# A change to a kernel

A Trainium2 kernel in raw Bass. Each change is traced through the code before it is run; then its result is given, and at the end why.

## The inputs

From the reference program:

~~~python
D_MODEL = 1024
BATCH = 1
SEQ = 1024
DEPTH = 1
RET_HEADS = 4
RET_DK = 64
RET_DV = 128
RET_QK = RET_HEADS * RET_DK
RET_V = RET_HEADS * RET_DV
CHUNK = 128
FOX_HEADS = 8
FOX_DH = 64
FOX_W = FOX_HEADS * FOX_DH
Q_BLOCK = 128
D_FF = -(-8 * D_MODEL // (3 * 256)) * 256
ROPE_BASE = 10000.0
EPS = 1e-6
IN_SIZES = (RET_QK, RET_QK, RET_V, RET_V, FOX_W, FOX_W, FOX_W, FOX_HEADS, D_MODEL, D_MODEL)
IN_COLS = sum(IN_SIZES)
ROPE_THETA = 10000.0
RMS_EPS = 1e-6
NEG_INF = -1e30
MLA_HEADS = 8
MLA_Q_RANK = 256
MLA_KV_RANK = 128
MLA_NOPE_DIM = 64
MLA_ROPE_DIM = 32
MLA_V_DIM = 64
MLA_QK_DIM = MLA_NOPE_DIM + MLA_ROPE_DIM
MLA_WIDTH = MLA_HEADS * MLA_V_DIM
DIL_CONFIGS = ((128, 1), (512, 4), (2048, 16))
DIL_GROUPS = len(DIL_CONFIGS)
DIL_HEADS_PER_GROUP = 8
DIL_HEAD_DIM = 64
DIL_HEADS = DIL_GROUPS * DIL_HEADS_PER_GROUP
DIL_QKV_WIDTH = DIL_HEADS * DIL_HEAD_DIM
DIL_WIDTH = DIL_HEADS_PER_GROUP * DIL_HEAD_DIM
IN_WIDTH = sum(IN_SPLITS)
def setup_inputs(seed=0):
    out = dict(first_inputs(seed))
    for name, value in second_inputs(seed + 1).items():
        if name != "x":
            out[name + "_2"] = value
    return out
def setup_inputs(seed=0):
    import zlib
    import numpy as np
    out = dict(_drawn_inputs(seed))
    spreads = {}
    factors = {'g_mix': 3.223,
     'g_ret_norm': 8.0,
     'g_fox_q': 8.0,
     'g_fox_k': 8.0,
     'g_ffn': 4.223,
     'attn_norm_g_2': 8.0,
     'b_gate_2': 22.437,
     'mla_q_norm_g_2': 8.0,
     'mla_kv_norm_g_2': 8.0,
     'final_norm_g_2': 2.669}
    for name, (base, spread) in spreads.items():
        noise = np.random.default_rng([zlib.crc32(name.encode()), seed]).standard_normal(out[name].shape)
        drawn = base * np.exp(spread * noise) if base else spread * noise
        out[name] = __import__('jax').numpy.asarray(drawn.astype(out[name].dtype))
    for name, factor in factors.items():
        out[name] = (out[name] * factor).astype(out[name].dtype)
    return out
~~~

## The kernel

This version passes the check below. Parts that the changes do not touch are left out, as marked.

~~~python
from contextlib import ExitStack
import numpy as np
import concourse.bass as bass
from concourse import mybir
F32 = mybir.dt.float32
F32R = mybir.dt.float32r
I32 = mybir.dt.int32
ACT = mybir.ActivationFunctionType
ALU = mybir.AluOpType
AX = mybir.AxisListType.X
P = 128
S = 1024
D = 1024
NT = S // P
KT = D // P
HALF = 512
D_FF = 2816
FT = D_FF // P
# ... lines 19 to 36 left out
        at, n = CONST[name]
# ... lines 38 to 68 left out
def weight_units(w):
    units = []
    def unit(*blocks):
        a = np.concatenate(blocks, 1)
        units.append(np.pad(a, ((0, 0), (0, HALF - a.shape[1]))))
# ... lines 74 to 90 left out
    def merge(parts, halves):
        def product(part, c):
            a, c0, n = part
            for k in range(0, n, 4):
                unit(*[rows(a, k + j, c0 + P * c, P) for j in range(4)])
        gate0, heads0, gate1, heads1 = parts
        for _ in range(halves):
            product(gate0, 0)
        product(gate1, 0)
        for c in range(KT):
            for part in ((gate0, gate1) if c + 1 < KT else ()):
# ... lines 102 to 119 stand in the diff
    uq, ukv = w["w_uq_2"][0], w["w_ukv_2"][0]
# ... lines 121 to 123 left out
    for what in AHEAD:
        if what == "qk":
            latent_head(0)
        elif what in ("v0", "v1"):
# ... lines 128 to 135 left out
    for h in range(8):
        blocks = [np.concatenate([rows(w2, k, C2[n] + 512 * g + 64 * h, 64) for n in ("q", "k")], 1)
                  for g in range(3) for k in range(KT)]
        blocks += [rows(w2, k, (C2["z_mla"] if h < 4 else C2["z_dil"]) + P * (h % 4), P) for k in range(KT)]
# ... lines 140 to 150 stand in the diff
        self.pos = {s: k + 1 for k, s in enumerate(steps)}
        assert len(self.pos) == self.per, "a step's name is not unique"
    def start(self, eng):
        if self.loops:
            eng.sem_inc(self.sem, self.per)
    def at(self, step, i=0):
        return i * self.per + (self.pos[step] + self.per if self.loops else self.pos[step])
    def did(self, ins, step):
        assert self.steps[self.n % self.per] == step, (step, self.steps[self.n % self.per])
        self.n += 1
        ins.then_inc(self.sem, 1)
    def wait(self, eng, step, i=0):
        eng.wait_ge(self.sem, self.at(step, i))
    def wait_before(self, eng, step, i=0):
        eng.wait_ge(self.sem, self.at(step, i) - self.per)
def flat(*parts):
    out = []
    for x in parts:
        out += [x] if isinstance(x, str) else list(x)
    return out
def build_two_blocks(nc, x, g_mix, b_forget, g_ret, g_fq, g_fk, g_ffn, pos, g_attn, b_gate,
                     g_mq, g_mkv, g_final, consts, stream, out, stop=None, dbg=None):
    root = ExitStack()
    with root:
        def sb(name, shape, dt=F32, scope=root):
            return scope.enter_context(nc.sbuf_tensor(name, shape, dt))
        def sem(name):
            return root.enter_context(nc.semaphore(name))
        def scratch(name, shape):
            return nc.dram_tensor(name, shape, F32, kind="Internal").ap()
        x_rows = x.rearrange("a (t p) d -> p (a t) d", p=P)
        out_rows = out.rearrange("a (t p) d -> p (a t) d", p=P)
        x1_dram = scratch("x1_dram", [P, NT, D])
# ... lines 184 to 189 stand in the diff
        wl = sb("wl", [P, 2, HALF], F32R)
        zeros = sb("zeros", [P, 1])
        hth = sb("hth", [P, KT, S], F32R)
        htl = sb("htl", [P, KT, S], F32R)
# ... lines 194 to 200 left out
        raw_in = [sem("raw_in0"), sem("raw_in1")]
        zero_set = sem("zero_set")
        w_hi, w_split, begun = sem("w_hi"), sem("w_split"), sem("units_begun")
# ... lines 204 to 221 left out
        def gemm_tokens(pe, units, n, u0, bank_free, line, steps, xh=hth, xl=htl, ready=None, tiles=range(NT), after=None, between=None):
            last = units[-1][-1]
# ... lines 224 to 258 left out
        def gemm_features(pe, blocks, u0, bank_free, line):
# ... lines 260 to 274 left out
        def feature_step(pe, u, k, bank, line, step, halves=(0, 1)):
# ... lines 276 to 278 left out
            for half in halves:
                for q, (w, a) in enumerate(((wh, hth), (wl, hth), (wh, htl))):
                    ins = nc.tensor.matmul(ps[:, bank + half, :], w[:, j, c:c + P], a[:, k, HALF * half:HALF * half + HALF],
                                           start=k == 0 and q == 0, stop=k == KT - 1 and q == 2)
                    if k % 4 == 0 and half == 0 and q == 0:
                        ins.then_inc(begun, 1)
            if k == KT - 1 and 1 in halves:
                line.did(ins, step)
        def feature_block(pe, u, bank, line, step, after=None):
            for k in range(KT):
                feature_step(pe, u, k, bank, line, step)
# ... lines 290 to 297 stand in the diff
                self.junk = sb(name + "_junk", [P, 2, HALF], F32, scope)
# ... lines 299 to 301 left out
                self.loaded, self.gain_in = [sem(f"{name}_loaded{t}") for t in range(NT if source is not None else 0)], sem(name + "_gain_in")
                ts = range(NT)
# ... lines 304 to 309 stand in the diff
                self.act_order = [("root", t) for t in ts] if final else [("root", 0), ("root", 1)] + (
                    [step for t in ts for step in (("root", t + 2), ("hi", t))][:-3] + [("hi", NT - 2), ("hi", NT - 1)] if whole else
                    [("root", 2), ("hi", 0), ("root", 3), ("hi", 1), ("hi", 2), ("hi", 3),
                     ("root", 4), ("root", 5), ("hi", 4), ("root", 6), ("hi", 5), ("root", 7), ("hi", 6), ("hi", 7)])
# ... lines 314 to 320 stand in the diff
                self.stored = sem(name + "_stored")
            def load_tile(self, act, t):
                act.dma_start(self.X[:, t, :], self.source[:, t, :]).then_inc(self.loaded[t], 16)
            def load(self, act):
                act.dma_start(self.G[:], self.gain.partition_broadcast(P)).then_inc(self.gain_in, 16)
            def tile_loaded(self, act, c, t):
                act.wait_ge(self.loaded[t], 16)
            def bank(self, t, h):
                return (2 * t + h) % 8 if self.source is not None else 4 * (t // 4) + (2 * t + h) % 4
# ... lines 330 to 350 left out
            def act(self, act, tile_ready, store=None):
                a, v, p = self.a, self.v, self.p
                whole = self.source is not None
                def root(t):
# ... lines 355 to 361 left out
                for what, t in self.act_order:
# ... lines 363 to 365 left out
                    for h in range(2):
                        p.wait(act, f"tr{t}.{h}")
# ... lines 368 to 373 stand in the diff
                for t in range(NT):
                    self.v.wait(sp, f"xn{t}")
                    sp.wait_ge(self.halved, t + 1)
                    sp.dma_start(out_rows[:, t, :], self.X[:, t, :]).then_inc(self.stored, 16)
                sp.wait_ge(self.stored, 16 * NT)
# ... lines 379 to 391 left out
            def scaled(self, dve, t):
# ... lines 393 to 402 left out
                cols = slice(HALF if self.final else 0, D)
                to = self.X[:, t, cols] if self.final else self.XN[:, t % 2, :]
                v.did(nc.vector.scalar_tensor_tensor(to, self.X[:, t, cols], self.r[:, 1, t:t + 1], self.G[:, cols], ALU.mult, ALU.mult), f"xn{t}")
            def lows(self, dve, t):
                for h in range(2):
                    self.a.wait(dve, f"hi{t}.{h}")
                    to = slice(P * t, P * t + P)
                    self.v.did(nc.vector.tensor_tensor(
                        htl[:, 4 * h:4 * h + 4, to],
                        ps[:, self.bank(t, h), :].rearrange("p (k n) -> p k n", k=4),
                        hth[:, 4 * h:4 * h + 4, to], ALU.subtract), f"lo{t}.{h}")
            def dve(self, dve):
                for t in range(NT):
                    self.lows(dve, t)
                    self.scaled(dve, t + 2)
# ... lines 418 to 450 left out
            def transposes(self, pe, t, bank_free):
                self.v.wait(pe, f"xn{t}")
                for h in range(2):
                    if self.source is not None and t >= 4:
# ... lines 455 to 460 stand in the diff
                        ins = nc.tensor.transpose(ps[:, self.bank(t, h), P * k:P * k + P],
                                                  self.XN[:, t % 2, P * (4 * h + k):P * (4 * h + k) + P], ident[:])
                    self.p.did(ins, f"tr{t}.{h}")
            def pe(self, pe, bank_free):
                for t in range(NT):
# ... lines 466 to 471 stand in the diff
                self.Z = sb("ret_z", [P, NT, HALF], F32, scope)
# ... lines 473 to 495 left out
                last = NT - 1
# ... lines 497 to 736 left out
            def __init__(self, kt, at, mask=None):
                self.kt, self.at, self.mask = kt, at, mask
        class Unit:
            def __init__(self, hh, q0, width, tiles, maxima):
                self.hh, self.q0, self.width, self.tiles, self.maxima = hh, q0, width, tiles, maxima
        class Streamed:
            HEADS, PROJ, MAX, OUT, LEAD, RING = 8, 2, 4, 6, 1, 2
# ... lines 744 to 936 left out
        class Fox(Streamed):
            MX_AT, ROW_AT, NEWTON = ((-7, -6, -5, -4), (-1, -1, -1, 0)), (-2, 4), 3
            V_BANKS = (0, 1, 6, 7)
            STEPS = (2, 0, 1, 2, 2, 2, 2, 1, 1, 1, 2)
# ... lines 941 to 972 left out
            def unit(self, qb):
                tiles = [KeyTile(k, max(0, P * (k - 4 * qb)), self.causal_t[:] if k >= 4 * qb else None) for k in range(4 * qb + 4)]
                return Unit(0, HALF * qb, HALF, tiles, [(P * (4 * qb + t + 1), causal_r[:]) for t in range(4)])
# ... lines 976 to 1211 left out
                self.a = Line(sem(name + "_act"), ["g0", "g1"])
# ... lines 1213 to 1257 left out
                def low(k):
                    dve.wait_ge(self.ch, k + 1)
                    nc.vector.tensor_tensor(htl[:, k, :], self.M[:, k, :], hth[:, k, :], ALU.subtract).then_inc(self.cl, 1)
# ... lines 1261 to 1319 left out
            def __init__(self, scope, merge):
                self.m = merge
                self.R = sb("heads_raw", [P, 8, S], F32, scope)
                self.inn = [sem(f"heads_in{k}") for k in range(8)]
                self.hi, self.lo = sem("heads_hi"), sem("heads_lo")
# ... lines 1325 to 1330 left out
            def dve(self, dve):
                for k in range(8):
                    dve.wait_ge(self.hi, k + 1)
                    nc.vector.tensor_tensor(self.m.OTl[:, k, :], self.R[:, k, :], self.m.OTh[:, k, :], ALU.subtract).then_inc(self.lo, 1)
                dve.wait_ge(self.lo, 8)
# ... lines 1336 to 1344 left out
            def load(self, act, k):
                q = k % 4
                act.dma_start(self.R[:, q, :], heads_dram[2 + k // 4][k % 4]).then_inc(self.inn[q], 16)
                act.dma_start(self.Z[:, q, :], sz_dram[k]).then_inc(self.inn[q], 16)
# ... lines 1349 to 1361 left out
                def product(k):
                    q = k % 4
                    dve.wait_ge(self.inn[q], 32 * (k // 4) + 32)
                    nc.vector.tensor_tensor(self.R[:, q, :], self.R[:, q, :], self.Z[:, q, :], ALU.mult).then_inc(self.gated, 1)
# ... lines 1366 to 1373 left out
        class OutProjection:
            TRANSPOSES = {4: 0, 6: 1}
            def __init__(self, name, norm, merge, source):
                self.norm, self.merge, self.source = norm, merge, source
                self.loaded, self.stored = sem(name + "_loaded"), sem(name + "_stored")
                self.v = Line(sem(name + "_dve"), [f"x{c}.{t}" for c in range(2) for t in range(NT)])
                self.p = Line(sem(name + "_pe"), [f"g{c}.{t}" for c in range(2) for t in range(NT)])
            def act(self, act):
                self.merge.py.wait(act, "y1", KT - 1)
                act.dma_start(self.norm.X[:], self.source).then_inc(self.loaded, 16)
            def summed(self, act, c, t):
                self.v.wait(act, f"x{c}.{t}")
            def store(self, act, t):
                act.dma_start(x1_dram[:, t, :], self.norm.X[:, t, :]).then_inc(self.stored, 16)
# ... lines 1388 to 1397 left out
            def merged_out(self, pe, t):
                m = self.merge
                line, step = ((m.a, "g0"), (m.v, "m0"), (m.a, "g1"), (m.v, "m1"))[t // 2]
# ... lines 1401 to 1403 left out
            def pe(self, pe, u0):
# ... lines 1405 to 1407 left out
                for c in range(2):
                    gemm_tokens(pe, [[(k, 0)] for k in range(KT)], HALF, u0 + 8 * c,
                                (lambda t: self.merged_out(pe, t)) if c == 0 else (lambda t: self.v.wait(pe, f"x0.{t}")),
# ... lines 1411 to 1444 stand in the diff
                        u = 4 * half + 2 * w + k // 4
                        if k % 4 == 0:
                            use_unit(pe, u0 + u)
                        for q, (m, a) in enumerate(((wh, hth), (wl, hth), (wh, htl))):
                            ins = nc.tensor.matmul(ps[:, bank + half, :], m[:, u % 2, P * (k % 4):P * (k % 4) + P],
                                                   a[:, k, HALF * half:HALF * half + HALF], start=k == 0 and q == 0, stop=k == KT - 1 and q == 2)
                            if k % 4 == 0 and q == 0:
                                ins.then_inc(begun, 1)
                        if between:
                            between(KT * w + k)
                    if half:
                        self.p.did(ins, which)
            def pe(self, pe, u0, bank_free):
# ... lines 1458 to 1498 stand in the diff
                    rounded(1, i)
                    norm.first_squares(act, self.summed, (2 * i - 4, 2 * i - 3))
                with act.Fori(6, FT // 2) as i:
                    rounded(1, i)
            def summed(self, act, c, t):
                act.wait_ge(self.added, NT * c + t + 1)
            def store(self, act, t):
                act.dma_start(x1_dram[:, t, :], self.X[:, t, :]).then_inc(self.stored, 16)
            def split(self, dve, c, i, s):
# ... lines 1508 to 1518 stand in the diff
                        self.split(dve, c, i, 1)
                    if c == 0:
                        dve.wait_ge(self.hi, FT + 1)
                        nc.vector.tensor_tensor(self.fl[:, 0, :], self.ff.FF[:, 0, :], self.fh[:, 0, :], ALU.subtract).then_inc(self.lo, 1)
# ... lines 1523 to 1535 left out
            def pe(self, pe, u0, norm):
# ... lines 1537 to 1539 left out
                def product(s, t, begins):
# ... lines 1541 to 1549 left out
                    if s == 1:
                        ins.then_inc(self.full, 1)
                def step(i, s, c, first=False, final=False):
                    u = u0 + FT * c + 2 * i + s
                    pe.wait_ge(self.lo, FT * c + 2 * i + s + 1)
                    use_unit(pe, u)
# ... lines 1556 to 1564 stand in the diff
                            if t == 0 and q == 0:
                                ins.then_inc(begun, 1)
                            if t == 0 and q == 1:
                                ins.then_inc(self.kdone, 1)
                        if final:
                            ins.then_inc(self.full, 1)
# ... lines 1571 to 1585 left out
        def rope(dve, line, i, prefix, x1, x2, cos, sin, t1, t2, loops=True):
# ... lines 1587 to 1745 left out
        class Latents(Streamed):
            LEAD, RING, PROJ = 2, 3, 3
# ... lines 1748 to 1780 left out
            def bank(self, h, what):
                return self.PROJ if h else {"q0": 4, "k0": 5, "q1": 6, "k1": 7}[what]
# ... lines 1783 to 1999 left out
            def __init__(self, g, tiles, c0, c1, mask):
                self.g, self.tiles, self.c0, self.c1, self.mask = g, tiles, c0, c1, mask
        class Dilated:
            HEADS, SLOTS, RING, LEAD = 8, 10, (2, 3, 0), 2
# ... lines 2004 to 2126 left out
            def bank(self, g):
                return 2 * (g % 2)
# ... lines 2129 to 2291 left out
                def low(s, g):
                    low_queries(s, g)
                    low_keys(s, g)
# ... lines 2295 to 2483 left out
                def sums(s):
                    v.wait(pe, f"cmb{s}")
                    for c in range(8):
                        ins = nc.tensor.transpose(ps[:, self.sums_bank(s), c:c + 1], self.OS[64:65, P * c:P * c + P], ident[64:65, 64:65])
                    p.did(ins, f"lt{s}")
# ... lines 2489 to 2533 left out
        def scoped(make):
            with ExitStack() as scope:
                return make(scope)
        norm1 = scoped(lambda s: NormStage("norm1", s, g_mix[0], source=x_rows))
        ret = scoped(Retention)
        fox = scoped(Fox)
        merge1 = scoped(lambda s: Merge("merge1", s, (0, 1), None))
# ... lines 2541 to 2551 stand in the diff
            lat = Latent(cts)
# ... lines 2553 to 2556 left out
        with ExitStack() as s:
            s.enter_context(nc.sbuf_tensor("merge2_inputs", [P, 8 * S * 2], F32))
            gate2 = GateHeads(s, merge2)
        norm4 = scoped(lambda s: NormStage("norm4", s, g_final, final=True))
        out1 = OutProjection("out1", norm2, merge1, x_rows)
        out2 = OutProjection("out2", norm4, merge2, x1_dram)
        u = {}
        at = 0
# ... lines 2565 to 2572 left out
        def _(sp):
            norm1.load_tile(sp, 1)
            sp.dma_start(ident[:], const("ident")).then_inc(ident_in, 16)
# ... lines 2576 to 2585 stand in the diff
            nc.gpsimd.memset(zeros[:], 0.0).then_inc(zero_set, 1)
            pool.wait_ge(zero_set, 1)
            pool.sem_inc(w_split, 2)
            with pool.Fori(0, N_UNITS // 2) as j:
                for s in range(2):
                    pool.wait_ge(raw_in[s], 16 * j + 16)
# ... lines 2592 to 2597 left out
        def _(act):
# ... lines 2599 to 2615 left out
            out1.act(act)
# ... lines 2617 to 2625 stand in the diff
            act.wait_ge(down.stored, 16 * NT)
# ... lines 2627 to 2629 left out
            act.wait_ge(ahead.stored, 32)
# ... lines 2631 to 2639 left out
        def _(dve):
# ... lines 2641 to 2652 left out
            split1.dve(dve)
# ... lines 2654 to 2660 stand in the diff
            mla.dve(dve)
# ... lines 2662 to 2670 left out
        def _(pe):
# ... lines 2672 to 2713 left out
~~~

## The check

Each version is built for the chip and then run in the instruction-level simulator with its race detector on. The run must end, and the outputs must be finite and agree with the reference within bounds. A version can fail by a data race, a semaphore race, a deadlock, NaN or inf, wrong values, a read of memory that it has not written, or a refusal by the build. The simulator fills memory that was never written with NaN and refuses most reads of bytes that still belong to an earlier tile. The race detector takes semaphore waits and drains, with what follows from them, as order. Queue order serves between TensorE's matmuls and transposes, except in the row-tile case below; on another engine it does not order a compute instruction's write after an earlier compute instruction's read, whatever the distance. It also counts as data races, when nothing orders them, two engines on one PSUM bank and 32-partition quadrant, reads included; two matmuls from different row tiles of one tiling mode into one bank and quadrant; and two Pool instructions in which different Q7 cores both read or both write the same 16 partitions, the cores being counted from each operand's start partition. A wait on an engine's compute instruction covers its earlier compute instructions. Most reads of SBUF or PSUM bytes last written under another tensor's name are refused, padding included.

## Change 1, to the kernel above

~~~diff
--- before.py
+++ after.py
@@ -102,18 +102,19 @@
                 product(part, c + 1)
             for part in (heads0, heads1):
                 product(part, c)
-    def plain(a, kts):
+    def plain(a, ks):
         for c in range(0, a.shape[1], HALF):
-            for k in range(kts):
+            for k in ks:
                 unit(rows(a, k, c, HALF))
     merge([(w1, C1["a_r"], 8), (w["w_ret_o"][0], 0, 4), (w1, C1["a_f"], 8), (w["w_fox_o"][0], 0, 4)], 1)
-    plain(w["w_out"][0], KT)
-    for c in range(FT):
+    plain(w["w_out"][0], range(KT))
+    def gate_and_up(c):
         blocks = [rows(w[n][0], k, P * c, P) for n in ("w_gate", "w_up") for k in range(KT)]
-        for half in range(2 if c == 0 else 1):
-            for b in range(0, 16, 4):
-                unit(*blocks[b:b + 4])
-    plain(w["w_down"][0], FT)
+        for b in range(0, 16, 4):
+            unit(*blocks[b:b + 4])
+    for c in (0, 0, 1):
+        gate_and_up(c)
+    plain(w["w_down"][0], FF_ORDER)
     for half in range(2):
         for k in range(KT):
             unit(rows(w2, k, C2["lat"], LAT))
@@ -140,11 +141,16 @@
         for b in range(0, len(blocks), 4):
             unit(*blocks[b:b + 4])
     merge([(w2, C2["g_mla"], 8), (w["w_o_mla_2"][0], 0, 4), (w2, C2["g_dil"], 8), (w["w_o_dil_2"][0], 0, 4)], 2)
-    plain(w["w_out_2"][0], KT)
+    plain(w["w_out_2"][0], range(KT))
+    for c in range(FT - PAIRED, FT):
+        gate_and_up(c)
     return np.stack(units)
+PAIRED = 20
+FF_ORDER = [FT - 2, FT - 1] + list(range(FT - 2))
 AHEAD = [0, 1, 2, 3, 4, 5, "v0", 6, 7, "v1", 8, 9, "qk", 10, 11, 12, 13, 14, 15]
-U_A, U_FOX, U_MERGE, U_OUT, U_UP, U_DOWN, U_LAT, U_MLA, U_DIL = 24, 28, 48, 16, 92, 44, 16, len(AHEAD) + 7, 80
+U_A, U_FOX, U_MERGE, U_OUT, U_UP, U_DOWN, U_LAT, U_MLA, U_DIL = 24, 28, 48, 16, 12, 44, 16, len(AHEAD) + 7, 80
 N_UNITS = U_A + U_FOX + 2 * U_MERGE + 2 + 2 * U_OUT + U_UP + U_DOWN + U_LAT + U_MLA + U_DIL
+N_ALL = N_UNITS + 4 * PAIRED
 class Line:
     def __init__(self, sem, steps, loops=False):
         self.sem, self.steps, self.per, self.loops, self.n = sem, steps, len(steps), loops, 0
@@ -184,6 +190,7 @@
         heads_dram = scratch("heads_dram", [4, 4, P, S])
         sz_dram = scratch("sz_dram", [8, P, S])
         vd_dram = scratch("vd_dram", [3, S, HALF])
+        ff_dram = scratch("ff_dram", [FT, P, S])
         ps = root.enter_context(nc.psum_tensor("ps", [P, 8, HALF], F32))
         raw = sb("raw", [P, 2, HALF])
         wh = sb("wh", [P, 2, HALF], F32R)
@@ -290,8 +297,8 @@
                 if after:
                     after(k)
         class NormStage:
-            def __init__(self, name, scope, gain, final=False, X=None, source=None):
-                self.gain, self.final, self.source = gain, final, source
+            def __init__(self, name, scope, gain, final=False, X=None, source=None, keeps=False):
+                self.gain, self.final, self.source, self.keeps = gain, final, source, keeps
                 self.X = sb(name + "_x", [P, NT, D], F32, scope) if X is None else X
                 self.G = sb(name + "_g", [P, D], F32, scope)
                 self.XN = sb(name + "_xn", [P, 2, D], F32, scope)
@@ -304,6 +311,7 @@
                 root = lambda t: [f"sq1.{t}", f"rt{t}"] if t < NT else []
                 scale = lambda t: [f"rec{t}", f"xn{t}"] if t < NT else []
                 two = lambda w, t: [f"{w}{t}.{h}" for h in range(2)]
+                highs = lambda t: flat(*[[f"hi{t}.{h}"] + [f"full{t}.{h}"] * (keeps and t >= 4) for h in range(2)])
                 whole = source is not None
                 first = ["warm"] if whole else [f"sq0.{t}" for t in ts] + ["warm"]
                 base = [] if whole else ["base"]
@@ -314,7 +322,7 @@
                 self.act_order = [step for step in self.act_order if step[1] < NT]
                 lows = (0, "s2", 1, "s3", 2, 3, "s4", "s5", 4, "s6", 5, "s7", 6, 7) if not whole else flat(*[[str(t), f"s{t + 2}"] for t in ts])
                 chain = [scale(int(x[1:])) if str(x)[0] == "s" else two("lo", int(x)) for x in lows]
-                self.a = Line(sem(name + "_act"), flat(first, *[root(t) if what == "root" else two("hi", t) for what, t in self.act_order]))
+                self.a = Line(sem(name + "_act"), flat(first, *[root(t) if what == "root" else highs(t) for what, t in self.act_order]))
                 self.v = Line(sem(name + "_dve"), flat(base, [f"xg{t}" for t in ts], *map(scale, ts)) if final else flat(base, scale(0), scale(1), *chain))
                 self.halved = sem(name + "_halved")
                 self.p = Line(sem(name + "_pe"), flat(*[two("tr", t) for t in ts]))
@@ -368,6 +376,10 @@
                         a.did(nc.scalar.activation(
                             hth[:, 4 * h:4 * h + 4, P * t:P * t + P],
                             ps[:, self.bank(t, h), :].rearrange("p (k n) -> p k n", k=4), ACT.Copy), f"hi{t}.{h}")
+                        if self.keeps and t >= 4:
+                            a.did(nc.scalar.activation(
+                                self.full[h][:, :, P * (t - 4):P * (t - 4) + P],
+                                ps[:, self.bank(t, h), :].rearrange("p (k n) -> p k n", k=4), ACT.Copy), f"full{t}.{h}")
                     if store:
                         store(act, t)
             def store_out(self, sp):
@@ -455,6 +467,8 @@
                         self.v.wait(pe, f"lo{t - 4}.{h}")
                     elif self.source is None and t % 4 >= 2:
                         self.v.wait(pe, f"lo{t - 2}.{h}")
+                        if self.keeps and t >= 6:
+                            self.a.wait(pe, f"full{t - 2}.{h}")
                     else:
                         bank_free(self.bank(t, h))
                     for k in range(4):
@@ -466,6 +480,8 @@
                     self.transposes(pe, t, bank_free)
             def ready(self, pe, half):
                 self.v.wait(pe, f"lo{4 * half + 3}.1")
+                if self.keeps and half:
+                    self.a.wait(pe, "full7.1")
         class Retention:
             LEAD = 2
             def __init__(self, scope):
@@ -1411,34 +1427,221 @@
                                 self.p, [f"g{c}.{t}" for t in range(NT)], ready=lambda k: pe.wait_ge(self.merge.cl, k + 1),
                                 between=between if c else None)
         class FeedForward:
+            ORDER = ("g1a", "s2x2", "s1x1", "s3x3", "g2c", "s4d", "u2x4")
+            BANK = dict(g1a=0, s2x2=1, s1x1=2, s3x3=1, g2c=0, s4d=2, u2x4=1)
+            RAW = dict(g1a=0, g2c=1, u2x4=3)
+            SUM = dict(s1x1=0, s2x2=1, s3x3=2, s4d=3)
             def __init__(self, scope, norm):
                 self.norm = norm
                 self.FF = sb("ff", [P, FT, S], F32, scope)
+                self.a, self.v, self.p = (Line(sem("up_" + e), steps) for e, steps in (("act", self.act_steps()), ("dve", self.dve_steps()), ("pe", self.pe_steps())))
+                self.raw_in = [sem("up_raw_in0"), sem("up_raw_in1")]
+                self.staged_out = [sem("up_staged_out0"), sem("up_staged_out1")]
+                self.back = [sem(f"up_back{n}") for n in range(len(self.BACK))]
+            BACK = ((2, 8), (8, 12), (12, 15), (15, 18), (18, FT))
+            def place(self, scope):
+                self.W = sb("up_raw", [P, 2, 4, HALF], F32, scope)
+                self.sums = sb("up_sums", [P, 4, HALF], F32, scope)
+                self.Wh = sb("up_wh", [P, 7, HALF], F32R, scope)
+                self.Wl = sb("up_wl", [P, 7, HALF], F32R, scope)
+                self.Xh = {x: sb(f"up_{x}h", [P, 4, HALF], F32R, scope) for x in ("x1", "x2", "x3")}
+                with ExitStack() as over:
+                    self.fx1, self.fx2, self.fx3 = (sb("up_" + x, [P, 4, HALF], F32, over)[:] for x in ("x1", "x2", "x3"))
+                self.Xl = {x: sb(f"up_{x}l", [P, 4, HALF], F32R, scope) for x in ("x1", "x2", "x3")}
+                with ExitStack() as over:
+                    self.c1, self.u, self.up2, self.gate2, self.sg1, self.up1 = (
+                        sb("up_" + n, [P, HALF], F32, over) for n in ("c1", "u", "up2", "gate2", "sg1", "up1"))
                 with ExitStack() as over:
                     self.g = sb("ff_gate", [P, 2, HALF * 2], F32, over)
-                self.a = Line(sem("up_act"), ["s0", "s1"], loops=True)
-                self.v = Line(sem("up_dve"), ["m0", "m1"], loops=True)
-                self.p = Line(sem("up_pe"), ["g0", "u0", "g1", "u1"], loops=True)
-            def act(self, act):
-                self.a.start(act)
-                with act.Fori(0, FT // 2) as i:
-                    for j in range(2):
-                        self.p.wait(act, f"g{j}", i)
-                        self.v.wait_before(act, f"m{j}", i)
-                        self.a.did(nc.scalar.activation(self.g[:, j, :], ps[:, 4 * j:4 * j + 2, :].rearrange("p a b -> p (a b)"), ACT.Silu), f"s{j}")
-            def dve(self, dve, in_last):
-                def product(i, j, to):
-                    self.a.wait(dve, f"s{j}", i)
-                    self.p.wait(dve, f"u{j}", i)
-                    self.v.did(nc.vector.tensor_tensor(to, self.g[:, j, :], ps[:, 4 * j + 2:4 * j + 4, :].rearrange("p a b -> p (a b)"), ALU.mult), f"m{j}")
-                self.v.start(dve)
-                last = FT // 2 - 1
-                with dve.Fori(0, last) as i:
-                    for j in range(2):
-                        product(i, j, self.FF[:, bass.ds(2 * i + j, 1), :].rearrange("p a b -> p (a b)"))
-                product(last, 0, self.FF[:, 2 * last, :])
-                in_last(dve)
-                product(last, 1, self.FF[:, 2 * last + 1, :])
+                    self.fx4 = sb("up_x4", [P, 4, HALF], F32, over)
+                k1, k2, t1, t2 = slice(0, 4), slice(4, 8), slice(0, HALF), slice(HALF, S)
+                self.Xh |= dict(a=hth[:, k1, t1], b=hth[:, k1, t2], c=hth[:, k2, t1], d=hth[:, k2, t2], x4=hth[:, k1, t2])
+                self.Xl |= dict(a=htl[:, k1, t1], b=htl[:, k1, t2], c=htl[:, k2, t1], d=htl[:, k2, t2], x4=htl[:, k1, t2])
+                self.norm.full = (self.fx3, self.fx2)
+            def act_steps(self):
+                his = lambda i: [f"hi{k}.{i}" for k in self.ORDER] if i < PAIRED else [""] * 7
+                out = flat("xh1", "xh3", "xh2", "s0", his(0), "s1", "xh4")
+                for i in range(PAIRED):
+                    h = his(i + 1)
+                    out += flat(f"c1.{i}", h[0:4], f"sg1.{i}", h[4:6], f"sg2.{i}", h[6])
+                return [x for x in out if x]
+            def dve_steps(self):
+                los = lambda i: [f"lo{k}.{i}" for k in self.ORDER] if i < PAIRED else [""] * 7
+                sums = lambda i: [f"{x}.{i}" for x in ("s1", "s2", "s3", "s4")] if i < PAIRED else []
+                out = flat("x1a", "x1", "x3", "x2", "xl1", "xl3", "x4a", "x4", "xl2", "m0", sums(0), los(0), "m1", "xl4")
+                for i in range(PAIRED):
+                    l = los(i + 1)
+                    out += flat(sums(i + 1), l[0], f"u.{i}", l[1:3], f"w.{i}", f"up2.{i}", l[3:5], f"gate2.{i}", l[5],
+                                f"up1.{i}", f"ff1.{i}", f"ff2.{i}", l[6])
+                return [x for x in out if x]
+            def pe_steps(self):
+                return ["g0", "u0", "g1", "u1"] + [f"{k}.{i}" for i in range(PAIRED) for k in self.ORDER]
+            def made(self, i, k):
+                return ps[:, 3 * (i % 2) + self.BANK[k], :]
+            def source(self, i, k):
+                return self.W[:, i % 2, self.RAW[k], :] if k in self.RAW else self.sums[:, self.SUM[k], :]
+            def sp(self, sp, stored):
+                def load(i):
+                    at = N_UNITS + 4 * i
+                    sp.dma_start(self.W[:, i % 2], stream[at:at + 4].rearrange("a p n -> p a n")).then_inc(self.raw_in[i % 2], 16)
+                def store(c):
+                    sp.dma_start(ff_dram[c], self.FF[:, c % 2, :]).then_inc(self.staged_out[c % 2], 16)
+                sp.wait_ge(stored, 16 * NT)
+                load(0)
+                load(1)
+                for c in range(2):
+                    self.v.wait(sp, f"m{c}")
+                    store(c)
+                for i in range(PAIRED):
+                    if i + 2 < PAIRED:
+                        self.v.wait(sp, f"lo{self.ORDER[-1]}.{i}")
+                        load(i + 2)
+                    if i < PAIRED - 2:
+                        self.v.wait(sp, f"ff2.{i}")
+                        store(i + 2)
+                for slot in range(2):
+                    sp.wait_ge(self.staged_out[slot], 16 * (FT // 2 - 1))
+                for n, (a, b) in enumerate(self.BACK):
+                    if n == 0:
+                        self.v.wait(sp, f"lo{self.ORDER[-1]}.{PAIRED - 1}")
+                    if n == 1:
+                        self.p.wait(sp, f"{self.ORDER[-1]}.{PAIRED - 1}")
+                    sp.dma_start(self.FF[:, a:b, :], ff_dram[a - 2:b - 2].rearrange("a p n -> p a n")).then_inc(self.back[n], 16)
+            def act(self, act, first_round):
+                a, v, p = self.a, self.v, self.p
+                copy = lambda out, x: nc.scalar.activation(out, x, ACT.Copy)
+                silu = lambda out, x: nc.scalar.activation(out, x, ACT.Silu)
+                def high(i, k):
+                    if k in self.RAW:
+                        act.wait_ge(self.raw_in[i % 2], 16 * (i // 2 + 1))
+                    else:
+                        v.wait(act, f"{k[0:2]}.{i}")
+                    a.did(copy(self.Wh[:, self.ORDER.index(k), :], self.source(i, k)), f"hi{k}.{i}")
+                v.wait(act, "x1")
+                a.did(copy(self.Xh["x1"][:], self.fx1), "xh1")
+                v.wait(act, "x3")
+                a.did(copy(self.Xh["x3"][:], self.fx3), "xh3")
+                v.wait(act, "x2")
+                a.did(copy(self.Xh["x2"][:], self.fx2), "xh2")
+                p.wait(act, "g0")
+                a.did(silu(self.g[:, 0, :], ps[:, 0:2, :].rearrange("p a b -> p (a b)")), "s0")
+                for k in self.ORDER:
+                    high(0, k)
+                p.wait(act, "g1")
+                a.did(silu(self.g[:, 1, :], ps[:, 4:6, :].rearrange("p a b -> p (a b)")), "s1")
+                v.wait(act, "x4")
+                p.wait(act, "u1")
+                a.did(copy(self.Xh["x4"], self.fx4[:]), "xh4")
+                for i in range(PAIRED):
+                    def after(k):
+                        p.wait(act, f"{k}.{i}")
+                    def next_high(k):
+                        if i + 1 < PAIRED:
+                            high(i + 1, k)
+                    after("g1a")
+                    if i:
+                        v.wait(act, f"up1.{i - 1}")
+                    else:
+                        v.wait(act, "m1")
+                    a.did(copy(self.c1[:], self.made(i, "g1a")), f"c1.{i}")
+                    next_high("g1a")
+                    for k in ("s2x2", "s1x1", "s3x3"):
+                        after(k)
+                        next_high(k)
+                    after("g2c")
+                    v.wait(act, f"ff1.{i - 1}" if i else "xl4")
+                    a.did(silu(self.sg1[:], self.made(i, "g2c")), f"sg1.{i}")
+                    next_high("g2c")
+                    after("s4d")
+                    next_high("s4d")
+                    if i == PAIRED - 1:
+                        first_round(act)
+                    v.wait(act, f"gate2.{i}")
+                    a.did(silu(self.gate2[:], self.gate2[:]), f"sg2.{i}")
+                    after("u2x4")
+                    next_high("u2x4")
+            def dve(self, dve, first_low):
+                a, v, p = self.a, self.v, self.p
+                tt = nc.vector.tensor_tensor
+                Xh, Xl = self.Xh, self.Xl
+                def low(i, k):
+                    n = self.ORDER.index(k)
+                    a.wait(dve, f"hi{k}.{i}")
+                    v.did(tt(self.Wl[:, n, :], self.source(i, k), self.Wh[:, n, :], ALU.subtract), f"lo{k}.{i}")
+                def sums(i):
+                    dve.wait_ge(self.raw_in[i % 2], 16 * (i // 2 + 1))
+                    g1, g2, u1, u2 = (self.W[:, i % 2, n, :] for n in range(4))
+                    s1, s2, s3, s4 = (self.sums[:, n, :] for n in range(4))
+                    v.did(tt(s1, u1, u2, ALU.add), f"s1.{i}")
+                    v.wait(dve, f"s1.{i}")
+                    v.did(tt(s2, s1, g1, ALU.subtract), f"s2.{i}")
+                    v.did(tt(s3, g1, u1, ALU.subtract), f"s3.{i}")
+                    v.wait(dve, f"s2.{i}")
+                    v.did(tt(s4, g2, s2, ALU.subtract), f"s4.{i}")
+                def product(j):
+                    a.wait(dve, f"s{j}")
+                    p.wait(dve, f"u{j}")
+                    v.did(tt(self.FF[:, j, :], self.g[:, j, :], ps[:, 4 * j + 2:4 * j + 4, :].rearrange("p a b -> p (a b)"), ALU.mult), f"m{j}")
+                self.norm.a.wait(dve, "full7.1")
+                v.did(tt(self.fx1, self.fx3, Xh["a"], ALU.subtract), "x1a")
+                v.wait(dve, "x1a")
+                v.did(tt(self.fx1, self.fx1, Xl["a"], ALU.subtract), "x1")
+                v.did(tt(self.fx3, self.fx2, self.fx3, ALU.subtract), "x3")
+                v.wait(dve, "x1")
+                v.did(tt(self.fx2, self.fx2, self.fx1, ALU.subtract), "x2")
+                for n, x in ((1, self.fx1), (3, self.fx3)):
+                    a.wait(dve, f"xh{n}")
+                    if n == 1:
+                        v.wait(dve, "x2")
+                    v.did(tt(Xl[f"x{n}"][:], x, Xh[f"x{n}"][:], ALU.subtract), f"xl{n}")
+                a.wait(dve, "xh2")
+                v.did(tt(self.fx4[:], Xh["c"], self.fx2, ALU.subtract), "x4a")
+                v.wait(dve, "x4a")
+                v.did(tt(self.fx4[:], self.fx4[:], Xl["c"], ALU.add), "x4")
+                v.did(tt(Xl["x2"][:], self.fx2, Xh["x2"][:], ALU.subtract), "xl2")
+                product(0)
+                sums(0)
+                for k in self.ORDER:
+                    low(0, k)
+                product(1)
+                a.wait(dve, "xh4")
+                v.did(tt(Xl["x4"], self.fx4[:], Xh["x4"], ALU.subtract), "xl4")
+                for i in range(PAIRED):
+                    def after(k):
+                        p.wait(dve, f"{k}.{i}")
+                    def next_low(k):
+                        if i + 1 < PAIRED:
+                            low(i + 1, k)
+                    staging = self.FF[:, i % 2, :]
+                    if i + 1 < PAIRED:
+                        sums(i + 1)
+                    next_low("g1a")
+                    a.wait(dve, f"c1.{i}")
+                    after("s2x2")
+                    v.did(tt(self.u[:], self.made(i, "s2x2"), self.c1[:], ALU.add), f"u.{i}")
+                    next_low("s2x2")
+                    next_low("s1x1")
+                    after("s3x3")
+                    v.did(tt(self.up2[:], self.made(i, "s3x3"), self.c1[:], ALU.add), f"w.{i}")
+                    v.wait(dve, f"w.{i}")
+                    v.did(tt(self.up2[:], self.made(i, "s1x1"), self.up2[:], ALU.add), f"up2.{i}")
+                    next_low("s3x3")
+                    next_low("g2c")
+                    after("s4d")
+                    v.wait(dve, f"u.{i}")
+                    v.did(tt(self.gate2[:], self.made(i, "s4d"), self.u[:], ALU.add), f"gate2.{i}")
+                    next_low("s4d")
+                    if i == PAIRED - 1:
+                        first_low(dve)
+                    after("u2x4")
+                    v.did(tt(self.up1[:], self.made(i, "u2x4"), self.c1[:], ALU.add), f"up1.{i}")
+                    a.wait(dve, f"sg1.{i}")
+                    v.wait(dve, f"up1.{i}")
+                    dve.wait_ge(self.staged_out[i % 2], 16 * (i // 2 + 1))
+                    v.did(tt(staging[:, 0:HALF], self.sg1[:], self.up1[:], ALU.mult), f"ff1.{i}")
+                    a.wait(dve, f"sg2.{i}")
+                    v.did(tt(staging[:, HALF:S], self.gate2[:], self.up2[:], ALU.mult), f"ff2.{i}")
+                    next_low("u2x4")
             def first_block(self, pe, u0, half, between=None):
                 for w, (which, bank) in enumerate((("g0", 0), ("u0", 2))):
                     for k in range(KT):
@@ -1458,41 +1661,68 @@
                 def between(n):
                     if n in (3, 6, 10, 12):
                         self.norm.transposes(pe, 4 + (3, 6, 10, 12).index(n), bank_free)
-                self.p.start(pe)
+                a, v, p = self.a, self.v, self.p
                 self.norm.ready(pe, 0)
                 self.first_block(pe, u0, 0, between)
                 self.norm.ready(pe, 1)
                 self.first_block(pe, u0, 1)
-                blocks = []
-                for j in range(2):
-                    for which, bank in (("g", 4 * j), ("u", 4 * j + 2)):
-                        blocks += [(hth, htl, k, bank, k == 0, f"{which}{j}" if k == 7 else None) for k in range(KT)]
-                gemm_features(pe, blocks[2 * KT:], u0 + 8, lambda bank: None, self.p)
-                with pe.Fori(1, FT // 2) as i:
-                    free = {0: lambda: self.a.wait_before(pe, "s0", i), 2: lambda: self.v.wait_before(pe, "m0", i),
-                            4: lambda: self.a.wait_before(pe, "s1", i), 6: lambda: self.v.wait_before(pe, "m1", i)}
-                    gemm_features(pe, blocks, u0 + 4 + 8 * i, lambda bank: free[bank](), self.p)
+                gemm_features(pe, [(hth, htl, k, bank, k == 0, step if k == 7 else None) for step, bank in (("g1", 4), ("u1", 6)) for k in range(KT)],
+                              u0 + 8, lambda bank: None, p)
+                for i in range(PAIRED):
+                    for n, k in enumerate(self.ORDER):
+                        v.wait(pe, f"lo{k}.{i}")
+                        if i == 0 and k in ("s2x2", "s1x1", "s3x3", "u2x4"):
+                            v.wait(pe, "xl" + k[3])
+                        if k == "g1a":
+                            if i < 2:
+                                v.wait(pe, f"m{i}")
+                            else:
+                                a.wait(pe, f"sg1.{i - 2}")
+                        elif k == "s2x2" and i >= 2:
+                            v.wait(pe, f"up1.{i - 2}")
+                        elif k == "s1x1" and i >= 2:
+                            v.wait(pe, f"gate2.{i - 2}")
+                        elif k == "s3x3":
+                            v.wait(pe, f"u.{i}")
+                        elif k == "g2c":
+                            a.wait(pe, f"c1.{i}")
+                        elif k == "s4d":
+                            v.wait(pe, f"up2.{i}")
+                        elif k == "u2x4":
+                            v.wait(pe, f"w.{i}")
+                        x = k[2:]
+                        begins, ends = k in ("g1a", "s2x2", "s1x1"), k not in ("g1a", "s2x2", "s1x1")
+                        for kt in range(4):
+                            for q, (w, m) in enumerate(((self.Wh, self.Xh), (self.Wl, self.Xh), (self.Wh, self.Xl))):
+                                ins = nc.tensor.matmul(self.made(i, k), w[:, n, P * kt:P * kt + P], m[x][:, kt, :],
+                                                       start=begins and kt == 0 and q == 0, stop=kt == 3 and q == 2, skip_group_check=not begins)
+                        p.did(ins, f"{k}.{i}")
         class Down:
             def __init__(self, scope, ff, x_dram):
                 self.ff, self.x_dram = ff, x_dram
-                self.fh, self.fl = hth, htl
+                self.fh, self.fl = hth[:, 4:6, :], htl[:, 4:6, :]
                 self.X = sb("down_x", [P, NT, D], F32, scope)
                 self.hi, self.lo, self.kdone = sem("down_hi"), sem("down_lo"), sem("down_kdone")
                 self.full, self.added = sem("down_full"), sem("down_added")
                 self.loaded, self.stored = sem("down_loaded"), sem("down_stored")
-            def act(self, act, u0, norm):
-                act.wait_ge(begun, u0 + 1)
-                for s in range(2):
-                    nc.scalar.activation(self.fh[:, s, :], self.ff.FF[:, s, :], ACT.Copy).then_inc(self.hi, 1)
-                self.ff.v.wait(act, "m1", FT // 2 - 1)
+            def first_round(self, act):
+                self.ff.v.wait(act, f"ff2.{PAIRED - 2}")
+                nc.scalar.activation(self.fh[:, 0, :], self.ff.FF[:, 0, :], ACT.Copy).then_inc(self.hi, 1)
+            def act(self, act, norm):
+                self.ff.v.wait(act, f"ff2.{PAIRED - 1}")
+                nc.scalar.activation(self.fh[:, 1, :], self.ff.FF[:, 1, :], ACT.Copy).then_inc(self.hi, 1)
                 act.dma_start(self.X[:], self.x_dram).then_inc(self.loaded, 16)
                 def rounded(c, i):
                     for s in range(2):
                         act.wait_ge(self.kdone, FT * c + 2 * i + s + 1)
                         nc.scalar.activation(self.fh[:, s, :], self.ff.FF[:, bass.ds(2 * i + s, 1), :].rearrange("p a b -> p (a b)"),
                                              ACT.Copy).then_inc(self.hi, 1)
-                with act.Fori(1, FT // 2) as i:
-                    rounded(0, i)
+                for n in range(2, FT):
+                    for m, (at, _) in enumerate(self.ff.BACK):
+                        if n == at:
+                            act.wait_ge(self.ff.back[m], 16)
+                    act.wait_ge(self.kdone, n + 1)
+                    nc.scalar.activation(self.fh[:, n % 2, :], self.ff.FF[:, n, :], ACT.Copy).then_inc(self.hi, 1)
                 with act.Fori(0, 2) as i:
                     rounded(1, i)
                 for i in range(2, 6):
@@ -1508,11 +1738,11 @@
                 dve.wait_ge(self.hi, FT * c + 2 * i + s + 1)
                 nc.vector.tensor_tensor(self.fl[:, s, :], self.ff.FF[:, bass.ds(2 * i + s, 1), :].rearrange("p a b -> p (a b)"),
                                         self.fh[:, s, :], ALU.subtract).then_inc(self.lo, 1)
-            def first_splits(self, dve):
-                for s in range(2):
-                    dve.wait_ge(self.hi, s + 1)
-                    nc.vector.tensor_tensor(self.fl[:, s, :], self.ff.FF[:, s, :], self.fh[:, s, :], ALU.subtract).then_inc(self.lo, 1)
+            def first_low(self, dve, s=0):
+                dve.wait_ge(self.hi, s + 1)
+                nc.vector.tensor_tensor(self.fl[:, s, :], self.ff.FF[:, s, :], self.fh[:, s, :], ALU.subtract).then_inc(self.lo, 1)
             def dve(self, dve, norm):
+                self.first_low(dve, 1)
                 for c in range(2):
                     with dve.Fori(1, FT // 2) as i:
                         self.split(dve, c, i, 0)
@@ -1556,9 +1786,9 @@
                     for t in range(NT):
                         if first and c:
                             pe.wait_ge(self.added, t + 1)
-                        elif first:
-                            line, last = ((self.ff.a, "s0"), (self.ff.v, "m0"), (self.ff.a, "s1"), (self.ff.v, "m1"))[t // 2]
-                            line.wait(pe, last, FT // 2 - 1)
+                        elif first and t < 6:
+                            line, last = ((self.ff.a, "sg1"), (self.ff.v, "up1"), (self.ff.v, "gate2"))[t % 3]
+                            line.wait(pe, f"{last}.{PAIRED - 2 + t // 3}")
                         for q, (a, b) in enumerate(((self.fh, wh), (self.fh, wl), (self.fl, wh))):
                             ins = nc.tensor.matmul(ps[:, t, :], a[:, s, P * t:P * t + P], b[:, s, :],
                                                    start=first and q == 0, stop=final and q == 2)
@@ -2541,11 +2771,14 @@
         with ExitStack() as s:
             s.enter_context(nc.sbuf_tensor("merge1_inputs", [P, 8 * S * 2], F32))
             split1 = SplitHeads(s, merge1)
-        norm2 = scoped(lambda s: NormStage("norm2", s, g_ffn[0]))
+        norm2 = scoped(lambda s: NormStage("norm2", s, g_ffn[0], keeps=True))
         ffs = ExitStack()
         with ffs:
             ff = FeedForward(ffs, norm2)
             down = Down(ffs, ff, x1_dram)
+        with ExitStack() as s:
+            s.enter_context(nc.sbuf_tensor("ff_staging", [P, 2, S], F32))
+            ff.place(s)
         norm3 = scoped(lambda s: NormStage("norm3", s, g_attn[0], X=down.X))
         cts = ExitStack()
         with cts:
@@ -2576,10 +2809,13 @@
             for t in range(2, NT):
                 norm1.load_tile(sp, t)
             sp.dma_start(small[:, 0:436], consts[:, 128:128 + 436]).then_inc(const_in, 16)
-            with sp.Fori(0, N_UNITS // 2) as j:
-                for s in range(2):
-                    sp.wait_ge(w_split, 2 * j + s + 1)
-                    sp.dma_start(raw[:, s, :], stream[bass.ds(2 * j + s, 1)].rearrange("a p n -> (a p) n")).then_inc(raw_in[s], 16)
+            for a, b in ((0, u["down"]), (u["down"], N_UNITS)):
+                with sp.Fori(a // 2, b // 2) as j:
+                    for s in range(2):
+                        sp.wait_ge(w_split, 2 * j + s + 1)
+                        sp.dma_start(raw[:, s, :], stream[bass.ds(2 * j + s, 1)].rearrange("a p n -> (a p) n")).then_inc(raw_in[s], 16)
+                if a == 0:
+                    ff.sp(sp, out1.stored)
             norm4.store_out(sp)
         @block.gpsimd
         def _(pool):
@@ -2617,9 +2853,9 @@
             norm2.load(act)
             norm2.first_squares(act, out1.summed, range(NT))
             norm2.act(act, out1.summed, out1.store)
-            ff.act(act)
             act.wait_ge(out1.stored, 16 * NT)
-            down.act(act, u["down"], norm3)
+            ff.act(act, down.first_round)
+            down.act(act, norm3)
             norm3.load(act)
             norm3.act(act, down.summed, down.store)
             lat.act(act)
@@ -2654,7 +2890,7 @@
             merge1.dve(dve)
             out1.dve(dve)
             dve.wait_ge(out1.stored, 16 * NT)
-            ff.dve(dve, down.first_splits)
+            ff.dve(dve, down.first_low)
             down.dve(dve, norm3)
             dve.wait_ge(down.stored, 16 * NT)
             lat.dve(dve, mla.stage_angles, mla.stage_keys)
~~~

### Trace

1. Hunks in order.
- Stream: `plain` takes a list of k; the first two gate/up groups stay in the main stream (`U_UP` 92 to 12), 20 groups move past `N_UNITS`; `w_down` follows `FF_ORDER`.
- `ff_dram` added.
- NormStage: `keeps`, ACT steps `full{t}.{h}` for t >= 4, extra PE waits.
- FeedForward: seven products per column pair, lines `up_act/up_dve/up_pe`, `raw_in`, `staged_out`, `back`, banks 0-2 and 3-5, many tiles laid over old ones by `place`.
- Down: `fh/fl` become rows 4:6 of `hth/htl`; first splits moved; unrolled first sweep waits on `back`.
- Main: norm2 `keeps=True`; the sp loop is split around `ff.sp`; call order changed on ACT.

2. Stream order. The down sweep consumes FT-2, FT-1, then 0..19. Group c = i+2 is staged in `FF[:, i % 2]`; i=18 leaves 20 in slot 0 and i=19 leaves 21 in slot 1. `ff_dram[a - 2:b - 2]` puts group 0 in FF[2] and group 19 in FF[21]. The order agrees with `[FT - 2, FT - 1] + list(range(FT - 2))`.

3. Algebra. With x1=b-a, x3=d-b, x2=d-x1, x4=c-x2 and s1=u1+u2, s2=s1-g1, s3=g1-u1, s4=g2-s2: bank 0 holds g1a then g1a+g2c, which is gate1. U=s2x2+g1a. Bank 1 gains s3x3; w=bank 1+c1; up2=w+s1x1. Bank 2 gains s4d; gate2=bank 2+u. Bank 1 gains u2x4; up1=bank 1+c1. All four are the Winograd forms, so the values are right if the order holds.

4. PSUM. Do `start=False` groups land on their partial sums? `g2c` follows `g1a` in bank 0 with no other start there, so the written bits stay set. The PSUM page of the Trainium skill allows a synchronised read of a partial sum; `a.wait(pe, f"c1.{i}")`, `v.wait(pe, f"u.{i}")` and `v.wait(pe, f"up2.{i}")` keep the readers apart from the next write. For i=0 banks 0-2 wait `m0`, which itself waits `s0` and `u0`; i=1 uses banks 3-5 after `m1`. These agree.

5. Staged stores. Slot 0 stores c=0,2,...,18, ten stores, count 160; `16 * (FT // 2 - 1)` is 160. `ff1.0` waits 16, after store(0); `ff1.18` waits 160. The reload FF[2:8] waits for the last `lo`, and the rest for the last product. No shortage.

6. Overlays, in KiB from the scope's base: staging 0-8, W 8-24, sums 24-32, Wh 32-46, Wl 46-60, Xh 60-84, fx1/fx2/fx3 and then Xl on the same 84-108, then c1,u,up2,gate2,sg1,up1 at 108-120, over g 108-116 and fx4 116-124. Does c1 overwrite g too early? `v.wait(act, "m1")` closes that for c1.0. sg1.0 waits `xl4`, so fx4 is finished. up1.0 comes after PE's u2x4.0, which waits `xl4`.

7. Since Xl lies over fx, `xl1` overwrites fx1 and needs x2's read finished: `if n == 1: v.wait(dve, "x2")` supplies it. `xl2` overwrites fx2 after `v.wait(dve, "x4a")` and `a.wait(dve, "xh2")`. Those hold.

8. The x chain itself, on DVE. Steps: x1a=1, x1=2, x3=3, x2=4 on `up_dve`, which does not loop. The lines:
`v.did(tt(self.fx1, self.fx1, Xl["a"], ALU.subtract), "x1")`
`v.did(tt(self.fx3, self.fx2, self.fx3, ALU.subtract), "x3")`
`v.wait(dve, "x1")`
`v.did(tt(self.fx2, self.fx2, self.fx1, ALU.subtract), "x2")`
x3 reads fx2; x2 writes fx2. Is the write ordered after that read? The wait is `wait_ge(sem, 2)`, met by x1a and x1 alone; x3's increment makes 3. A wait on x1 covers instructions earlier than x1, and x3 is later. No other wait stands between x3 and x2. Queue order on the Vector engine does not order a write after an earlier read under the check. So x3's read and x2's write of all of fx2 are unordered. The in-place x3 over fx3 is sound, since the wait on `x1a` precedes it. This order is missing on every schedule, in straight-line code.

9. Could another engine supply that order? ACT's `xh3` waits x3, but DVE waits `xh3` only at n=3, after x2 is issued. PE's waits on this line come later still. Nothing closes it.

10. The first turn of `sums`. `low(0, "s1x1")` reads sums[0] on DVE. Then come low(0, ...) for the rest, product(1) with waits on ACT `s1` and PE `u1`, the wait on `xh4`, `xl4`, and `sums(1)`, whose s1.1 writes sums[0]. ACT's `s1` waits g1; PE's `u1` precedes every wait on a `lo`; `xh4` waits x4 (before the lows) and u1; raw_in[1] is a DMA load. None covers lo s1x1.0. This is a second write after read without order. For a middle turn, i=5, `sums(6)` follows `v.wait(dve, "up1.4")`, and every reading low of group 5 precedes up1.4, so only the first turn is open.

11. Loop temporaries. w.{i+1} overwrites up2, read by ff2.i; the wait on s3x3.{i+1} follows PE's wait on u.{i+1}, which covers ff2.i. u.{i+1} overwrites u after `v.wait(dve, "up1.i")`, which covers gate2.i. These close.

12. Down's start. `first_round` writes hth row 4 after PE s4d.19, the last reader of c and d, so it is free; slot 1 comes after ff2.19. The sp engine holds back down's units until `ff.sp` ends, and nothing in `ff.sp` needs them, so no cycle appears.

13. Weighing. Nothing printed shows a refusal by the build, a hang or wrong algebra. The earliest certain fault is x2 writing fx2 with only a wait on x1 behind x3's read; s1.1 against low s1x1.0 follows. The forecast is a data race reported by the detector, first on the bytes of `up_x2`.

Verdict before the run: it fails with a data race (chance of passing: 6 in 100).

### Result

The version failed with a data race.

~~~text
PsumBankConflict: PSUM bank conflict (core 0): DVE READ(ps) and the earlier Activation READ(ps) both use PSUM bank 4, partitions 0-31, and nothing orders them: the earlier instruction is Activation instruction #514 and engine DVE is only synchronized with Activation instructions through #513.
Prior Instruction I-1334 : ACT Activation out=[dt.float32@up_x3_set:[[2048, 128], [512, 4], [1, 128]]] in=[dt.float32@ps_set+2048:[[4096, 128], [1, 512]], 0, 1, 0] func=ActivationFunctionType.Copy  update:S[norm2_act]++1
Current Instruction I-5473 : DVE TensorTensor wait:S[norm2_act]>=30 out=[dt.float32r@htl_set+512:[[8192, 128], [1024, 4], [1, 128]]] in=[dt.float32@ps_set+2048:[[4096, 128], [1, 512]], dt.float32r@hth_set+512:[[8192, 128], [1024, 4], [1, 128]]] op=AluOpType.subtract  update:S[norm2_dve]++1
~~~

## Trying a fix

The message names a fault that the trace missed. DVE instruction I-5473 waits for `norm2_act` >= 30 and reads PSUM bank 4; ACT instruction I-1334 also reads bank 4 and writes `up_x3`. In `act_order` terms of `NormStage`, 9 leading steps, six roots (12) and `hi0` to `hi3` (8) make 29, so `hi4.0` is 30 and the new `full4.0` is 31. `lows` waits only for `hi{t}.{h}`, so the added `full` copy may still be reading when `lo4.0` reads. The same holds for every t >= 4. `lows` has to wait for the `full` step, which covers `hi` too; waiting there is right because `full` cannot wait for `lo` without delaying both. Steps 8 and 10 name two more unordered pairs at printed lines: `x2` behind `x3`'s read of `fx2`, and `s1.1` behind `los1x1.0`. Both are mended too: wait for `x3`, and for the previous group's last low on `sums`.

~~~diff
--- before.py
+++ after.py
@@ -418,5 +418,5 @@
             def lows(self, dve, t):
                 for h in range(2):
-                    self.a.wait(dve, f"hi{t}.{h}")
+                    self.a.wait(dve, f"full{t}.{h}" if self.keeps and t >= 4 else f"hi{t}.{h}")
                     to = slice(P * t, P * t + P)
                     self.v.did(nc.vector.tensor_tensor(
@@ -1570,4 +1570,6 @@
                     v.did(tt(self.Wl[:, n, :], self.source(i, k), self.Wh[:, n, :], ALU.subtract), f"lo{k}.{i}")
                 def sums(i):
+                    if i:
+                        v.wait(dve, f"los4d.{i - 1}")
                     dve.wait_ge(self.raw_in[i % 2], 16 * (i // 2 + 1))
                     g1, g2, u1, u2 = (self.W[:, i % 2, n, :] for n in range(4))
@@ -1588,5 +1590,5 @@
                 v.did(tt(self.fx1, self.fx1, Xl["a"], ALU.subtract), "x1")
                 v.did(tt(self.fx3, self.fx2, self.fx3, ALU.subtract), "x3")
-                v.wait(dve, "x1")
+                v.wait(dve, "x3")
                 v.did(tt(self.fx2, self.fx2, self.fx1, ALU.subtract), "x2")
                 for n, x in ((1, self.fx1), (3, self.fx3)):
~~~

Each `full` copy waits only for its transposes, so the later wait in `lows` adds no cycle, and all eight reads in banks 4 to 7 become ordered. The waits for `x3` and `los4d` name steps issued earlier on DVE, so they cannot deadlock and no count changes. The remaining risk is another fault hidden behind the first: the many overlaid tiles, the reload into `FF`, or left-out lines of `Down`. The printed waits of the paired products close when recounted. Chance of passing: 66 in 100.

The patched version passed the check.

The run confirms that the three edits together pass; the patched version was not run on a chip. The wait in `lows` cures the reported conflict. It gives up only the overlap of `lo{t}.{h}` with the `full` copy of the same bank, for t >= 4. The reason given above, that `full` waiting for `lo` would delay both, is wrong: by the printed step orders that wait would order the pair too, and would hold back `full{t}.{h}` and ACT's later steps, but not that `lo{t}.{h}`. The waits on `x3` and `los4d` were tested by no run alone, so the faults they address stay supported by the code, not by a message.

## Why change 1 failed

Two engines must not touch one PSUM bank and quadrant unordered, reads included: the check states this rule. The Trainium skill's PSUM page agrees: a ScalarE read beside a VectorE read raised `PSUM_COLLISION`, mostly with wrong data, so a run on the chip can go wrong if the reads overlap. Before the change, `hi{t}.{h}` was ACT's only read of the transposes that `lo{t}.{h}` reads, and the wait on it in `lows` was enough.

The trace in hindsight. The forecast was right, but by a wrong cause: the trace never followed `full` against `lows`.

Step 1 listed the `full` steps, and no later step took them up; step 4 tested only the feed-forward's banks.

Step 13 is false: "The earliest certain fault is x2 writing fx2". The pair `lo4.0` and `full4.0`, in norm2, comes earlier.

Steps 8 and 10 name further missing orders, x3's read before x2's write and the first `sums(1)`. The code supports both, but the failing run stopped before either.

To carry over. When a change adds a second read of a PSUM bank on one engine, recheck every other engine's wait that named the first read: the new read must be ordered with that engine's access too, since two engines' reads of one bank and quadrant also conflict. Either the other engine waits for the new read, or the new read waits for the other engine's access.
